# A change to a kernel

A Trainium2 kernel in Tile. Each change is traced through the code before it is run; then its result is given, and at the end why.

## The inputs

From the reference program:

~~~python
D_MODEL = 1024
BATCH = 1
SEQ = 256
DEPTH = 2
GRID_W = 64
CTX_LEN = 256
D_FF = 2816
H_RET = 4
RET_DV = D_MODEL // H_RET
RET_DK = RET_DV // 2
RET_CHUNK = 128
H_DIFF = 8
DIFF_DV = D_MODEL // H_DIFF
DIFF_DH = DIFF_DV // 2
Q_BLOCK = 128
ROPE_BASE = 10000.0
RET_DECAY_EXP0 = 5.0
EPS = 1e-6
N_MOD = 9
SPLIT_SIZES = (H_RET * RET_DK, H_RET * RET_DK, H_RET * RET_DV, H_RET * RET_DV,
               H_DIFF * 2 * DIFF_DH, H_DIFF * 2 * DIFF_DH, H_DIFF * DIFF_DV, 2 * D_MODEL)
SPLIT_POINTS = tuple(int(v) for v in np.cumsum(SPLIT_SIZES)[:-1])
IN_WIDTH = int(sum(SPLIT_SIZES))
kernel_name = "hybrid_retention_diffattn_dit_block"
_drawn_inputs = setup_inputs
def setup_inputs(seed: int = 0) -> dict:
    key = jax.random.key(seed)
    ks = jax.random.split(key, 15)
    f32 = jnp.float32
    nrm = lambda k, shape, s: s * jax.random.normal(k, shape, f32)
    decay0 = jnp.log(2.0 ** (RET_DECAY_EXP0 + jnp.arange(H_RET, dtype=f32)) - 1.0)
    return {
        "x": nrm(ks[0], (BATCH, SEQ, D_MODEL), 1.0),
        "c": nrm(ks[1], (BATCH, D_MODEL), 1.0),
        "ctx": nrm(ks[2], (BATCH, CTX_LEN, D_MODEL), 1.0),
        "c_ctx": nrm(ks[3], (D_MODEL,), 1.0),
        "w_ada": nrm(ks[4], (DEPTH, D_MODEL, N_MOD * D_MODEL), D_MODEL ** -0.5),
        "b_ada": nrm(ks[5], (DEPTH, N_MOD * D_MODEL), 0.02),
        "norm_w": 1.0 + nrm(ks[6], (DEPTH, 6, D_MODEL), 0.02),
        "ffn_w_in": nrm(ks[7], (DEPTH, 2, D_MODEL, 2 * D_FF), D_MODEL ** -0.5),
        "ffn_w_out": nrm(ks[8], (DEPTH, 2, D_FF, D_MODEL), D_FF ** -0.5),
        "w_in": nrm(ks[9], (DEPTH, D_MODEL, IN_WIDTH), D_MODEL ** -0.5),
        "w_out": nrm(ks[10], (DEPTH, D_MODEL, D_MODEL), D_MODEL ** -0.5),
        "ret_decay_logit": decay0[None, None, :] + nrm(ks[11], (DEPTH, 2, H_RET), 0.1),
        "ret_gn_w": 1.0 + nrm(ks[12], (DEPTH, H_RET * RET_DV), 0.02),
        "diff_lambda": nrm(ks[13], (DEPTH, 4, DIFF_DH), 0.1),
        "diff_subln_w": 1.0 + nrm(ks[14], (DEPTH, DIFF_DV), 0.02),
    }
def setup_inputs(seed=0):
    import zlib
    import numpy as np
    out = dict(_drawn_inputs(seed))
    spreads = {}
    factors = {'ret_gn_w': 5.383, 'diff_lambda': 3.055, 'diff_subln_w': 4.861}
    for name, (base, spread) in spreads.items():
        noise = np.random.default_rng([zlib.crc32(name.encode()), seed]).standard_normal(out[name].shape)
        drawn = base * np.exp(spread * noise) if base else spread * noise
        out[name] = jnp.asarray(drawn.astype(out[name].dtype))
    for name, factor in factors.items():
        out[name] = (out[name] * factor).astype(out[name].dtype)
    return out
~~~

## The kernel

This version passes the check below. Parts that the changes do not touch are left out, as marked.

~~~python
import math
from collections import deque
from contextlib import ExitStack
import numpy as np
import concourse.bass as bass
import concourse.tile as tile
from concourse import mybir
from concourse.masks import make_identity
F32 = mybir.dt.float32
F32R = mybir.dt.float32r
BF16 = mybir.dt.bfloat16
AF = mybir.ActivationFunctionType
ALU = mybir.AluOpType
AX = mybir.AxisListType
P = 128
D = 1024
KD = 8
T = 256
L = 2
FF = 2816
NF = FF // P
HR = 4
HD = 8
EPS = 1e-6
LAT, CTX = 0, 1
LAG = 2
def build(ctx, tc, a):
    nc = tc.nc
    mm = nc.tensor.matmul
    act = nc.scalar.activation
    dve = nc.vector
    pool = nc.gpsimd
    cst = ctx.enter_context(tc.tile_pool(name="cst", bufs=1))
    rawp = ctx.enter_context(tc.tile_pool(name="rawp", bufs=4))
    adap = ctx.enter_context(tc.tile_pool(name="adap", bufs=4))
    wp = ctx.enter_context(tc.tile_pool(name="wp", bufs=5))
    hp = ctx.enter_context(tc.tile_pool(name="hp", bufs=4))
    rp = ctx.enter_context(tc.tile_pool(name="rp", bufs=1))
    t4 = ctx.enter_context(tc.tile_pool(name="t4", bufs=3))
    jp = ctx.enter_context(tc.tile_pool(name="jp", bufs=1))
    t2 = ctx.enter_context(tc.tile_pool(name="t2", bufs=5))
    sm = ctx.enter_context(tc.tile_pool(name="sm", bufs=4))
    lay = ctx.enter_context(tc.tile_pool(name="lay", bufs=1))
    psp = ctx.enter_context(tc.tile_pool(name="psp", bufs=1, space=bass.MemoryType.PSUM))
    drp = ctx.enter_context(tc.tile_pool(name="drp", bufs=3, space=bass.MemoryType.DRAM))
    class Ring:
        def __init__(self, pl, nm, n):
            self.pl, self.nm, self.free, self.of = pl, nm, deque(range(n)), {}
        def get(self, shape, dt=F32):
            i = self.free.popleft()
            t = self.pl.tile(list(shape), dt, tag=f"{self.nm}{i}", name=f"{self.nm}{i}")
            self.of[id(t)] = (i, t)
            return t
        def put(self, *ts):
            for t in ts:
                self.free.append(self.of.pop(id(t))[0])
    banks = Ring(psp, "ps", 8)
    slots = Ring(rp, "r", 15)
    def bank():
        return banks.get([P, 512])
    def slot(shape, dt=F32):
        return slots.get(shape, dt)
    def tmp4(shape, dt=F32):
        return t4.tile(shape, dt, tag="t4", name="t4")
    def tmp2(shape=(P, 512), dt=F32):
        return t2.tile(list(shape), dt, tag="t2", name="t2")
    def small(n, tag):
        return sm.tile([P, n], F32, tag=tag, name=tag)
    def lsmall(n, tag):
        return lay.tile([P, n], F32, tag=tag, name=tag)
    ident = cst.tile([P, P], F32, name="ident")
    make_identity(nc, ident)
    cneg = cst.tile([P, 8], F32, name="cneg")
    pool.memset(cneg, -0.5)
    ccc = cst.tile([P, KD, 2], F32, name="ccc")
    nc.scalar.dma_start(ccc, a["ccc"])
    bada = cst.tile([P, L, 9, 8], F32, name="bada")
    nwc = cst.tile([P, L, 6, 8], F32, name="nwc")
    sel = cst.tile([P, 2], F32, name="sel")
    def wada0(q):
        wt = []
        for z in range(4):
            r = slot([P, 2, 512])
            nc.sync.dma_start(r, a["wada0"][q][:, z * 1024:(z + 1) * 1024])
            wt.append(r)
        return wt
    wts = [wada0(0)]
    pool.dma_start(bada, a["bada"])
    pool.dma_start(nwc, a["nwc"])
    pool.dma_start(sel, a["sel"])
    X = [cst.tile([P, D], F32, name=f"X{t}") for t in range(4)]
    for t in range(2):
        nc.scalar.dma_start(X[t], a["xin"][t])
    rtab = cst.tile([P, 2, 256], F32, name="rtab")
    dtab = cst.tile([P, 2, 256], F32, name="dtab")
    def load(src, halves=(0, 1), pl=rawp, nm="raw"):
        rs = []
        for j in halves:
            r = pl.tile([P, 1024], F32, tag=nm, name=nm)
            nc.sync.dma_start(r, src[:, j * 1024:(j + 1) * 1024])
            rs.append(r)
        return rs
    def split(src, pin=False):
        keep = tc.keep_in_program_order if pin else (lambda z: z)
        w = wp.tile([P, 2, 1024], F32R, tag="w", name="w")
        keep(nc.scalar.copy(w[:, 0, :], src))
        keep(dve.tensor_tensor(out=w[:, 1, :], in0=src, in1=w[:, 0, :], op=ALU.subtract))
        return w
    cs = {}
    def load_cs(conds):
        for c in conds:
            cs[c] = slot([P, D])
            nc.sync.dma_start(cs[c], a["cc"][c].partition_broadcast(P))
            tc.keep_in_program_order(act(cs[c], cs[c], AF.Silu))
    def ada_gen(l, m, out, conds):
        for u in range(4):
            r = load(a["wada"][l, m * 4 + u], pl=adap, nm="ada")
            for j in range(2):
                for c in conds:
                    junk = jp.tile([P, D], BF16, tag="jd", name="jd")
                    dve.tensor_tensor_reduce(
                        out=junk, in0=r[j], in1=cs[c],
                        scale=1.0, scalar=0.0, op0=ALU.mult, op1=ALU.add,
                        accum_out=out[:, c, 2 * u + j:2 * u + j + 1])
            yield
    def pump(g, n=1):
        for _ in range(n):
            if next(g, 1) == 1:
                return
    def conds_of(l, s):
        return (LAT, CTX) if (l < L - 1 or s == 0) else (LAT,)
    def shsc_conds(l, s):
        return (LAT, CTX) if (l < L - 1 or s < 2) else (LAT,)
    def ada_shsc(l, s):
        conds = shsc_conds(l, s)
        sh = small(16, "adar").rearrange("p (c k) -> p c k", c=2)
        sc = small(16, "adar").rearrange("p (c k) -> p c k", c=2)
        A = small(16, "adaA").rearrange("p (c k) -> p c k", c=2)
        B = small(16, "adaB").rearrange("p (c k) -> p c k", c=2)
# ... lines 140 to 157 left out
    def ada_gate(l, s, weight):
        conds = conds_of(l, s)
        G2 = small(16, "adag")
        G = G2.rearrange("p (c k) -> p c k", c=2)
        scr = drp.tile([2, D], F32, tag="scr", name="scr")
        def gen():
# ... lines 164 to 170 left out
            gk = bank()
            nc.tensor.transpose(gk[:n, :P], G2[:, :n], ident)
            rows = sm.tile([16, P], F32, tag="grow", name="grow")
            dve.tensor_copy(rows[:n], gk[:n, :P])
            banks.put(gk)
            pool.dma_start(scr.rearrange("c (k p) -> (c k) p", p=P)[:n], rows[:n])
        def fetch():
            gb = {}
            for c in conds:
                gb[c] = slot([P, D])
                pool.dma_start(gb[c], scr[c].partition_broadcast(P))
            return gb
        return gen(), fetch
    def chain(*gs):
        for g in gs:
            for _ in g:
                yield
    def rstd_of(ss, n, w=1):
        m = small(8, "rm")
        pool.tensor_scalar(out=m[:, :w], in0=ss, scalar1=1.0 / n, scalar2=EPS, op0=ALU.mult, op1=ALU.add)
        r = small(8, "rr")
        pool.tensor_tensor(out=r[:, :w], in0=m[:, :w], in1=cneg[:, :w], op=ALU.pow)
        return r
    def rstd_2(ss):
        m = small(2, "pm")
        pool.tensor_scalar(out=m[:, 0:1], in0=ss[:, 0:1], scalar1=1.0 / D, scalar2=EPS, op0=ALU.mult, op1=ALU.add)
        pool.tensor_scalar(out=m[:, 1:2], in0=ss[:, 1:2], scalar1=1.0 / D, scalar2=m[:, 0:1], op0=ALU.mult, op1=ALU.add)
        r = small(1, "pr")
        pool.tensor_tensor(out=r, in0=m[:, 1:2], in1=cneg[:, 0:1], op=ALU.pow)
        return r
    def norm_xn(c, alloc):
        xs = []
        for j in range(2):
            t = 2 * c + j
            ss = small(2, "ss")
            for hf in range(2):
                junk = jp.tile([P, 512], BF16, tag="ja", name="ja")
                act(junk, X[t][:, hf * 512:(hf + 1) * 512], AF.Square, accum_out=ss[:, hf:hf + 1])
            r = rstd_2(ss)
            xn = alloc([P, D])
            dve.tensor_scalar(out=xn, in0=X[t], scalar1=r, scalar2=None, op0=ALU.mult)
            xs.append(xn)
        return xs
    def norm_q(c, q, xs, AB, h):
        A, B = AB
        bk = bank()
        b = bk.rearrange("p (k n) -> p k n", k=2)
        for kk in range(2):
            k = 2 * q + kk
            for j in range(2):
                nc.tensor.transpose(b[:, kk, j * P:(j + 1) * P], xs[j][:, k * P:(k + 1) * P], ident)
        hf = tmp2([P, 2, 256])
        for kk in range(2):
            k = 2 * q + kk
            act(hf[:, kk, :], b[:, kk, :], AF.Identity, bias=B[:, c, k:k + 1], scale=A[:, c, k:k + 1])
        banks.put(bk)
        hH = h[q][:, :, 0, c * 256:(c + 1) * 256]
        dve.tensor_copy(hH, hf)
        dve.tensor_tensor(out=h[q][:, :, 1, c * 256:(c + 1) * 256], in0=hf, in1=hH, op=ALU.subtract)
    def norm_pair(c, AB, h):
        xs = norm_xn(c, tmp4)
        for q in range(4):
            norm_q(c, q, xs, AB, h)
    def new_h():
        return [hp.tile([P, 2, 2, 512], F32R, tag="h", name="h") for _ in range(4)]
    def start(AB):
        h = new_h()
        norm_pair(LAT, AB, h)
        return h, None
    def post_norm(t, yb, Gb, out=None):
        c = t // 2
        ss = small(2, "ss")
        us = []
        for hf in range(2):
            junk = jp.tile([P, 512], BF16, tag="ja", name="ja")
            act(junk, yb[hf], AF.Square, accum_out=ss[:, hf:hf + 1])
            u = tmp2()
            dve.tensor_tensor(out=u, in0=yb[hf], in1=Gb[c][:, hf * 512:(hf + 1) * 512], op=ALU.mult)
            us.append(u)
            banks.put(yb[hf])
        r = rstd_2(ss)
        for hf in range(2):
            xs = X[t][:, hf * 512:(hf + 1) * 512]
            dve.scalar_tensor_tensor(out=xs, in0=us[hf], scalar=r, in1=xs, op0=ALU.mult, op1=ALU.add)
            if out is not None:
                nc.sync.dma_start(out[t][:, hf * 512:(hf + 1) * 512], xs)
    def mm3(o, wH, wL, xH, xL, start, stop):
        mm(o, lhsT=wH, rhs=xH, start=start, stop=False)
        mm(o, lhsT=wH, rhs=xL, start=False, stop=False)
        mm(o, lhsT=wL, rhs=xH, start=False, stop=stop)
    def fin_w(l, i, f, halves=(0, 1), pin=False):
        return [split(r, pin) for r in load(a["fin"][l, i, f], halves)]
    def fin_part(h, ks, fs, ws, abs_, c0, c1):
        for k in ks:
            for f in fs:
                wt = ws[f][k // 4].rearrange("p s (k n) -> p s k n", k=4)
                for z in range(2):
                    lw = wt[:, :, k % 4, z * P:(z + 1) * P]
                    mm3(abs_[f][z][:, c0:c1], lw[:, 0], lw[:, 1], h[k // 2][:, k % 2, 0, c0:c1],
                        h[k // 2][:, k % 2, 1, c0:c1], k == 0, k == KD - 1)
    def ffn(l, i, st, AB, fetch, pairs, side, nside, after=None, out=None):
        h, begun = st
        def fin_mm(fs, ws, abs_, c0, c1):
            fin_part(h, range(KD), fs, ws, abs_, c0, c1)
        NT = 2 * len(pairs)
        N = 256 * len(pairs)
        g = {}
        def fin_ev(f, ab):
            if f % 2 == 0:
                g[f // 2] = slot([P, 2, 512])
            sg = tmp2()
            act(sg[:, :N], ab[0][:, :N], AF.Silu)
            dve.tensor_tensor(out=g[f // 2][:, f % 2, :N], in0=ab[1][:, :N], in1=sg[:, :N], op=ALU.mult)
            banks.put(*ab)
        f0 = 0
        if begun is not None:
            f0 = len(begun)
            for f in range(f0):
                fin_ev(f, begun[f])
        elif len(pairs) == 2:
            w01 = [fin_w(l, i, 0), fin_w(l, i, 1)]
            ab01 = [[bank(), bank()], [bank(), bank()]]
            fin_mm((0, 1), w01, ab01, 0, 256)
            xs = norm_xn(CTX, tmp4)
            for q in range(4):
                norm_q(CTX, q, xs, AB, h)
            fin_mm((0, 1), w01, ab01, 256, 512)
            for f in range(2):
                fin_ev(f, ab01[f])
            f0 = 2
        load_cs(pairs)
        NP = NF // 2
        done = [0, 0]
        def pump_to_here():
            done[0] += 1
            want = min(nside, -(-done[0] * nside // (NF - f0 + NP - 3)))
            pump(side, want - done[1])
            done[1] = want
        for f in range(f0, NF):
            w = fin_w(l, i, f, pin=False)
            ab = [bank(), bank()]
            fin_mm((0,), [w], [ab], 0, N)
# ... lines 313 to 315 left out
        def fout_w(f2):
            r = load(a["fout"][l, i, f2])
            ws = [split(r[0]), split(r[1])]
            if f2 < NP - 2:
                gt = hp.tile([P, 2, 2, 512], F32R, tag="h", name="gs")
                gs = [gt[:, 0], gt[:, 1]]
            else:
                gs = [slot([P, 2, 512], F32R) for _ in range(2)]
            for j in range(2):
                gsrc = g[f2][:, j, :N]
                nc.scalar.copy(gs[j][:, 0, :N], gsrc)
                dve.tensor_tensor(out=gs[j][:, 1, :N], in0=gsrc, in1=gs[j][:, 0, :N], op=ALU.subtract)
            slots.put(g[f2])
            return ws, gs
        def fout_mm(t, j, ws, gs, start, stop, halves=(0, 1)):
            gH = gs[j][:, 0, t * P:(t + 1) * P]
            gL = gs[j][:, 1, t * P:(t + 1) * P]
            for hf in halves:
                cs_ = slice(hf * 512, (hf + 1) * 512)
                mm3(y[t][hf], gH, gL, ws[j][:, 0, cs_], ws[j][:, 1, cs_], start, stop)
        for f2 in range(NP - 2):
            ws, gs = fout_w(f2)
            for j in range(2):
                for t in range(NT):
                    fout_mm(t, j, ws, gs, f2 == 0 and j == 0, False)
            pump_to_here()
        for _ in side:
            pass
        slots.put(*cs.values())
        cs.clear()
        tail = [fout_w(NP - 2), fout_w(NP - 1)]
        Gb = fetch()
        for t in range(NT):
            for hf in range(2):
                for e in range(2):
                    for j in range(2):
                        fout_mm(t, j, tail[e][0], tail[e][1], False, e == 1 and j == 1, (hf,))
            post_norm(t, y[t], Gb, out)
            if t == 1 and after is not None:
                after()
        slots.put(*tail[0][1], *tail[1][1], *Gb.values())
    def mixer(l, st, AB, fetch, after):
        h = st[0]
        last = l == L - 1
        lam_init = 0.8 - 0.6 * math.exp(-0.3 * l)
        BOTH = (LAT, CTX)
        QP = BOTH if not last else (LAT,)
        NQ = len(QP)
        K = {}
        o, y, M = {}, {}, {}
        gr = lay.tile([P, 4, 4], F32, tag="gr", name="gr")
# ... lines 367 to 370 left out
        def step():
            it = sideq[0]
            if next(it[0], 1) == 1:
                sideq.popleft()
                done.add(it[3])
                return False
            it[2] -= 1
            return True
        def tick():
            clock[0] += 1
            if sideq:
                n = -(-sideq[0][2] // max(1, sideq[0][1] - clock[0]))
                while n > 0 and sideq:
                    step()
                    n -= 1
        def defer(key, gen, within, steps):
            sideq.append([gen, clock[0] + within, steps + 1, key])
        def need(key):
            while key not in done:
                step()
        def flush():
            while pend:
                pend.pop(0)()
        def proj_w(b):
            r = load(a["win"][l, b])
            return [split(r[0]), split(r[1])]
        def proj_c(ws, c, ev):
            b0 = bank()
            bk = b0.rearrange("p (j n) -> p j n", j=2)
            for j in range(2):
                t = 2 * c + j
                for k in range(KD):
                    wt = ws[k // 4].rearrange("p s (k n) -> p s k n", k=4)
                    mm3(bk[:, j], h[k // 2][:, k % 2, 0, t * P:(t + 1) * P], h[k // 2][:, k % 2, 1, t * P:(t + 1) * P],
                        wt[:, 0, k % 4], wt[:, 1, k % 4], k == 0, k == KD - 1)
            flush()
            post = ev(c, bk)
            banks.put(b0)
            if post is not None:
                pend.append(post)
            tick()
        def proj(b, pairs, ev):
            ws = proj_w(b)
            for c in pairs:
                proj_c(ws, c, ev)
        def projT(b, pairs, ev):
            ws = proj_w(b)
            for c in pairs:
                projT_c(ws, c, ev)
        def projT_c(ws, c, ev):
            b0 = bank()
            bk = b0.rearrange("p (j n) -> p j n", j=2)
            cs_ = slice(c * 256, (c + 1) * 256)
            for j in range(2):
                js = slice(j * P, (j + 1) * P)
                for k in range(KD):
                    wt = ws[k // 4].rearrange("p s (k n) -> p s k n", k=4)
                    mm3(bk[:, j], wt[:, 0, k % 4, js], wt[:, 1, k % 4, js], h[k // 2][:, k % 2, 0, cs_],
                        h[k // 2][:, k % 2, 1, cs_], k == 0, k == KD - 1)
            flush()
            ev(c, bk)
            banks.put(b0)
            tick()
        def rotate(b, tab, half):
            q, w = tmp2([P, 2, 256]), tmp2([P, 2, 256])
            dve.tensor_tensor(out=q, in0=b, in1=tab[:, 0].unsqueeze(1).broadcast_to([P, 2, 256]), op=ALU.mult)
            for p0 in range(0, P, half):
                p1 = p0 ^ half
                dve.tensor_tensor(out=w[p0:p0 + half], in0=b[p1:p1 + half],
                                  in1=tab[p0:p0 + half, 1].unsqueeze(1).broadcast_to([half, 2, 256]), op=ALU.mult)
            dve.tensor_tensor(out=q, in0=q, in1=w, op=ALU.add)
            return q
        def ev_ret(H, Lo, scale):
            def ev(c, b):
                q = rotate(b, rtab, 64) if c == LAT else b
                sl = slice(c * 256, (c + 1) * 256)
                act(H[:, :, sl], q, AF.Copy, scale=scale)
                dve.scalar_tensor_tensor(out=Lo[:, :, sl], in0=q, scalar=scale, in1=H[:, :, sl],
                                         op0=ALU.mult, op1=ALU.subtract)
            return ev
        def ev_diff(H, Lo):
            def ev(c, b):
                q = rotate(b, dtab, 32) if c == LAT else b
                sl = slice(c * 256, (c + 1) * 256)
                for m in range(2):
                    own, oth = slice(64 * m, 64 * m + 64), slice(64 - 64 * m, 128 - 64 * m)
                    nc.scalar.copy(H[m][own, :, sl], q[own])
                    dst = H[m][oth, :, sl] if Lo is None else Lo[m][own, :, sl]
                    dve.tensor_tensor(out=dst, in0=q[own], in1=H[m][own, :, sl], op=ALU.subtract)
                    if Lo is not None:
                        nc.scalar.copy(H[m][oth, :, sl], q[own])
                        nc.scalar.copy(Lo[m][oth, :, sl], Lo[m][own, :, sl])
            return ev
        def ev_V(dst):
            def ev(c, b):
                nc.scalar.copy(dst[:, 2 * c:2 * c + 2, :], b)
            return ev
        def ev_V2(H, Lo):
            def ev(c, b):
                nc.scalar.copy(H[:, 2 * c:2 * c + 2, :], b)
                dve.tensor_tensor(out=Lo[:, 2 * c:2 * c + 2, :], in0=b, in1=H[:, 2 * c:2 * c + 2, :], op=ALU.subtract)
            return ev
        def mixer_consts():
            r = {}
            sub = lay.tile([P, P], F32, tag="sub", name="sub")
# ... lines 476 to 485 left out
            lex = lsmall(2, "lex")
            tc.keep_in_program_order(act(lex, lsum, AF.Exp))
            nlam = lsmall(1, "nlam")
            dve.scalar_tensor_tensor(out=nlam, in0=lex[:, 1:2], scalar=-lam_init, in1=lex[:, 0:1],
# ... lines 490 to 497 left out
            dz = lsmall(8, "dz")
            tc.keep_in_program_order(act(dz, dx, AF.Exp))
            dn = lsmall(8, "dn")
            dve.tensor_scalar(out=dn, in0=dz, scalar1=2.0, scalar2=None, op0=ALU.add)
# ... lines 502 to 520 left out
        def diff_attn(u, KH, KL, Q, dv):
# ... lines 522 to 552 left out
            def weigh(c, k0, NK, tt, hh, e):
# ... lines 554 to 572 left out
                if u not in o:
                    o[u] = slot([P, 4, 256])
                for tt in range(2):
                    for hh in range(2):
                        dve.scalar_tensor_tensor(out=o[u][:, 2 * c + tt, hh * P:(hh + 1) * P],
                                                 in0=ob[:, tt, hh * P:(hh + 1) * P],
                                                 scalar=r[:, 2 * tt + hh:2 * tt + hh + 1], in1=K["sub"],
                                                 op0=ALU.mult, op1=ALU.mult)
                banks.put(obs[c])
            for c in QP:
                k0, NK = (0, 512) if c == LAT else (256, 256)
                for tt in range(2):
                    for hh in range(2):
                        if len(lag) == LAG:
                            weigh(*lag.popleft())
                        lag.append((c, k0, NK, tt, hh, score(c, k0, NK, 2 * c + tt, hh)))
                        yield
            while lag:
                weigh(*lag.popleft())
                yield
            slots.put(*KH, *KL, *Q, dv)
        def ret_decay(hd):
            lg, lgn, lg256 = K["lg"], K["lgn"], K["lg256"]
            gnb = lay.tile([P, 256], F32, tag="gnb", name="gnb")
            pool.dma_start(gnb, a["gnw"][l, hd * 256:(hd + 1) * 256].partition_broadcast(P))
            tc.keep_in_program_order(
                dve.tensor_scalar(out=gnb, in0=gnb, scalar1=0.25, scalar2=None, op0=ALU.mult))
            f_, b_ = slice(hd, hd + 1), slice(4 + hd, 5 + hd)
            W = lay.tile([P, 2, 384], F32, tag="W", name="W")
            strip = tmp2([P, 384])
# ... lines 603 to 607 left out
            dve.tensor_tensor(out=u, in0=u, in1=u2, op=ALU.add)
            act(u, u, AF.Exp)
            dve.scalar_tensor_tensor(out=W[:, 0], in0=strip, scalar=0.0, in1=u, op0=ALU.is_equal, op1=ALU.add)
            u2 = tmp2([P, 384])
            act(u2, strip, AF.Exp, bias=lg256[:, b_], scale=lgn[:, b_])
            act(W[:, 1], strip, AF.Exp, bias=lg256[:, f_], scale=lg[:, f_])
            dve.tensor_tensor(out=W[:, 1], in0=W[:, 1], in1=u2, op=ALU.add)
            return W, gnb
        def ret_head(hd, W, gnb, kk, qq, vv):
            hl = hd % 2
            for c in QP:
                q0 = c * 256
                kt = (0, 1, 2, 3) if c == LAT else (2, 3)
                AT = []
                for p2 in range(len(kt) // 2):
                    b0 = bank()
                    b = b0.rearrange("p (j n) -> p j n", j=2)
                    z = 0 if (c == CTX or p2 == 0) else 1
                    af = tmp2([P, 2, 256])
                    for jj in range(2):
                        j = kt[2 * p2 + jj]
                        ks, qs = slice(j * P, (j + 1) * P), slice(q0, q0 + 256)
                        mm3(b[:, jj], kk[0][:, hl, ks], kk[1][:, hl, ks], qq[0][:, hl, qs], qq[1][:, hl, qs], True, True)
                        dve.tensor_tensor(out=af[:, jj], in0=b[:, jj], in1=W[:, z, 128 - 128 * jj:384 - 128 * jj],
                                          op=ALU.mult)
                    banks.put(b0)
                    at = tmp4([P, 2, 2, 256], F32R)
                    nc.scalar.copy(at[:, 0], af)
                    dve.tensor_tensor(out=at[:, 1], in0=af, in1=at[:, 0], op=ALU.subtract)
                    AT.append(at)
                yield
                if hd not in y:
                    y[hd] = slot([P, 4, 256])
                yt = y[hd]
                y0 = bank()
# ... lines 643 to 649 left out
                for i in range(2):
# ... lines 651 to 656 left out
                    dve.scalar_tensor_tensor(out=yt[:, t, :], in0=yb[:, i],
                                             scalar=mv[:, i, 0:1], in1=gnb,
                                             op0=ALU.subtract, op1=ALU.mult)
                banks.put(y0)
                yield
            slots.put(*vv)
            if hl:
                slots.put(*kk, *qq)
        def ev_gB(u):
            def ev(c, b):
                th = tmp2([P, 2, 256])
                act(th, b, AF.Tanh, scale=0.5)
                oc = o[u][:, 2 * c:2 * c + 2]
                dve.scalar_tensor_tensor(out=oc, in0=th, scalar=1.0, in1=oc, op0=ALU.add, op1=ALU.mult)
            return ev
        def ev_rg(hd):
            def ev(c, b):
                th = tmp2([P, 2, 256])
                act(th, b, AF.Tanh, scale=0.5)
                dve.scalar_tensor_tensor(out=th, in0=th, scalar=1.0, in1=b, op0=ALU.add, op1=ALU.mult)
                for j in range(2):
                    t = 2 * c + j
                    ys = y[hd][:, t]
                    dve.scalar_tensor_tensor(out=ys, in0=ys, scalar=gr[:, t, hd:hd + 1],
                                             in1=th[:, j], op0=ALU.mult, op1=ALU.mult)
            return ev
        def ev_gA(u):
            def ev(c, b):
                th = tmp2([P, 2, 256])
                act(th, b, AF.Tanh, scale=0.5)
                dve.scalar_tensor_tensor(out=th, in0=th, scalar=1.0, in1=y[u][:, 2 * c:2 * c + 2], op0=ALU.add, op1=ALU.mult)
                dve.tensor_tensor(out=th, in0=th, in1=o[u][:, 2 * c:2 * c + 2], op=ALU.add)
                def post():
                    t0 = bank()
                    tb = t0.rearrange("p (k n) -> p k n", k=2)
                    for j in range(2):
                        for z in range(2):
                            nc.tensor.transpose(tb[:, z, j * P:(j + 1) * P], th[:, j, z * P:(z + 1) * P], ident)
                    for z in range(2):
                        mt = M[2 * u + z]
                        mH = mt[:, 0, c * 256:(c + 1) * 256]
                        nc.scalar.copy(mH, tb[:, z])
                        dve.tensor_tensor(out=mt[:, 1, c * 256:(c + 1) * 256], in0=tb[:, z], in1=mH, op=ALU.subtract)
                    banks.put(t0)
                return post
            return ev
        def diff_blocks(u):
            KH = [slot([P, 2, 512], F32R) for _ in range(2)]
            KL = [slot([P, 2, 512], F32R) for _ in range(2)]
            Q = [slot([P, 2, 512], F32R) for _ in range(2)]
            dv = slot([P, 4, 256])
            ek, eq = ev_diff(KH, KL), ev_diff(Q, None)
            if u == 0:
                wk, wq = proj_w(16), proj_w(12)
                projT_c(wk, LAT, ek)
                norm_pair(CTX, AB, h)
                projT_c(wq, LAT, eq)
                projT_c(wk, CTX, ek)
                if not last:
                    projT_c(wq, CTX, eq)
                K.update(mixer_consts())
            else:
                projT(16 + u, BOTH, ek)
                projT(12 + u, QP, eq)
# ... lines 721 to 724 left out
        def rkq_blocks(z):
            kk = [slot([P, 2, 512], F32R) for _ in range(2)]
            qq = [slot([P, 2, 512], F32R) for _ in range(2)]
            rkq[z] = (kk, qq)
            projT(2 + z, BOTH, ev_ret(kk[0], kk[1], 128 ** -0.5))
            projT(z, QP, ev_ret(qq[0], qq[1], 1.0))
        def rv_block(hd):
            vv = [slot([P, 4, 256], F32R) for _ in range(2)]
            dec = ret_decay(hd)
            proj(4 + hd, BOTH, ev_V2(*vv))
            flush()
            defer(f"r{hd}", ret_head(hd, *dec, *rkq[hd // 2], vv), 1 + NQ, 2 * NQ)
        def gB_block(u):
            need(f"d{u}")
            proj(28 + u, QP, ev_gB(u))
        def merge_blocks(u):
            need(f"r{u}")
            proj(8 + u, QP, ev_rg(u))
            for z in range(2):
                M[2 * u + z] = slot([P, 2, 512], F32R)
            proj(24 + u, QP, ev_gA(u))
            slots.put(o[u], y[u])
        diff_blocks(0)
        rkq_blocks(0)
# ... lines 749 to 765 left out
        rv_block(3)
        gB_block(3)
        merge_blocks(2)
        merge_blocks(3)
        flush()
        NT = 2 * len(QP)
        yb = [[bank(), bank()] for _ in range(NT)]
        def wo_w(u):
            r = load(a["wout"][l, u])
            return [split(r[0]), split(r[1])]
        def wo_mm(t, k, w, start, stop, halves=(0, 1)):
            for hf in halves:
                cs_ = slice(hf * 512, (hf + 1) * 512)
                mm3(yb[t][hf], M[k][:, 0, t * P:(t + 1) * P], M[k][:, 1, t * P:(t + 1) * P],
                    w[:, 0, cs_], w[:, 1, cs_], start, stop)
        n0 = 4 - NQ
        for u in range(n0):
            w = wo_w(u)
            for j in range(2):
                for t in range(NT):
                    wo_mm(t, 2 * u + j, w[j], u == 0 and j == 0, False)
        w = sum((wo_w(u) for u in range(n0, 4)), [])
        Gb = fetch()
        for t in range(NT):
            for hf in range(2):
                for k in range(2 * n0, 8):
                    wo_mm(t, k, w[k - 2 * n0], False, k == 7, (hf,))
            post_norm(t, yb[t], Gb)
            if t == 1:
                after()
        slots.put(*M.values(), *Gb.values())
    def startup():
        A = small(16, "adaA").rearrange("p (c k) -> p c k", c=2)
        B = small(16, "adaB").rearrange("p (c k) -> p c k", c=2)
        AB = (A, B)
        h = new_h()
        cz = lay.tile([P, KD, 32], F32, tag="gnb", name="cz")
        dve.memset(cz, 0.0)
        act(cz[:, :, 0:2], ccc, AF.Silu)
        xs = {}
        fs = range(3)
        ws = [[] for _ in fs]
        abs_ = [[bank(), bank()] for _ in fs]
        for q in range(4):
            wt = wts.pop(0) if wts else wada0(q)
            if q == 0:
                xs[LAT] = norm_xn(LAT, tmp4)
            if q % 2 == 0:
                for f in fs:
                    ws[f] += fin_w(0, 0, f, (q // 2,))
            if q == 0:
                for t in range(2, 4):
                    nc.sync.dma_start(X[t], a["xin"][t])
                xs[CTX] = norm_xn(CTX, slot)
            bk = bank()
            for rnd in range(2):
                for z in range(4):
                    mm(bk[32 * z:32 * z + 32, :], lhsT=cz[:, 2 * z + rnd, :], rhs=wt[z][:, rnd, :],
                       start=rnd == 0, stop=rnd == 1)
            rows = tmp2()
            dve.tensor_copy(rows, bk)
            banks.put(bk)
            slots.put(*wt)
            if q:
                fin_part(h, (2 * q - 2, 2 * q - 1), fs, ws, abs_, 0, 512)
            b2 = bank()
            for j in range(4):
                mm(b2[:, 2 * j:2 * j + 2], lhsT=rows[:, j * P:(j + 1) * P], rhs=sel, start=True, stop=True)
            for c in range(2):
                dk = slice(2 * q, 2 * q + 2)
                bv = b2[:, 0:8].rearrange("p (m d c) -> p m d c", m=2, d=2)
                dve.tensor_tensor(out=B[:, c, dk], in0=bv[:, 0, :, c], in1=bada[:, 0, 0, dk], op=ALU.add)
                dve.tensor_tensor(out=A[:, c, dk], in0=bv[:, 1, :, c], in1=bada[:, 0, 1, dk], op=ALU.add)
                dve.scalar_tensor_tensor(out=A[:, c, dk], in0=A[:, c, dk], scalar=1.0, in1=nwc[:, 0, 0, dk],
                                         op0=ALU.add, op1=ALU.mult)
            banks.put(b2)
            for c in (LAT, CTX):
                norm_q(c, q, xs[c], AB, h)
        slots.put(*xs[CTX])
        fin_part(h, (6, 7), fs, ws, abs_, 0, 512)
        nc.sync.dma_start(rtab, a["rtab"])
        nc.sync.dma_start(dtab, a["dtab"])
        return AB, (h, abs_)
    AB, st0 = startup()
    box = [st0]
    for l in range(L):
        last = l == L - 1
        g0, F0 = ada_gate(l, 0, 0.5)
        gs1, AB1 = ada_shsc(l, 1)
        g1, F1 = ada_gate(l, 1, 1.0)
        gs2, AB2 = ada_shsc(l, 2)
        ffn(l, 0, box.pop(), AB, F0, (LAT, CTX), chain(g0, gs1, g1, gs2), 24,
            after=lambda: box.append(start(AB1)))
        mixer(l, box.pop(), AB1, F1, after=lambda: box.append(start(AB2)))
        g2, F2 = ada_gate(l, 2, 0.5)
        if last:
            ffn(l, 1, box.pop(), AB2, F2, (LAT,), g2, 5, out=a["out"])
        else:
            gs, AB = ada_shsc(l + 1, 0)
            ffn(l, 1, box.pop(), AB2, F2, (LAT, CTX), chain(g2, gs), 13, after=lambda: box.append(start(AB)))
def rope_tables():
    def ang(pos, half):
        inv = (np.float32(10000.0) ** (-np.arange(half, dtype=np.float32) / np.float32(half))).astype(np.float32)
        return (pos.astype(np.float32)[:, None] * inv[None, :]).astype(np.float32)
    t = np.arange(T)
    r = ang(t, 64)
    c, s = np.cos(r), np.sin(r)
    rt = np.stack([np.concatenate([c, c], 1), np.concatenate([-s, s], 1)], 0)
    d = np.concatenate([ang(t // 64, 16), ang(t % 64, 16)], 1)
    c, s = np.cos(d), np.sin(d)
    dt = np.stack([np.concatenate([c, c, c, c], 1), np.concatenate([-s, s, -s, s], 1)], 0)
    def lay(z):
        return np.ascontiguousarray(z.transpose(2, 0, 1), dtype=np.float32)
    return lay(rt), lay(dt)
def strip_table():
    return (np.arange(384)[None, :] - 128 - np.arange(P)[:, None]).astype(np.float32)
def layout(i):
    f = {k: np.asarray(v) for k, v in i.items()}
    a = {}
    a["xin"] = np.concatenate([f["x"][0], f["ctx"][0]], 0).reshape(4, P, D)
    a["ccc"] = np.stack([f["c"][0], f["c_ctx"]], 1).reshape(KD, P, 2).transpose(1, 0, 2)
    a["sel"] = (np.arange(P)[:, None] % 32 == np.arange(2)[None, :]).astype(np.float32)
    a["wada0"] = f["w_ada"][0, :, 0:2 * D].reshape(KD, P, 2, 4, 256).transpose(3, 1, 0, 2, 4).reshape(4, P, 4096)
    a["cc"] = np.stack([f["c"][0], f["c_ctx"]], 0)
    a["wada"] = f["w_ada"].transpose(0, 2, 1).reshape(L, 36, 2, P, D).transpose(0, 1, 3, 2, 4).reshape(L, 36, P, 2 * D)
    a["bada"] = f["b_ada"].reshape(L, 9, 8, P).transpose(3, 0, 1, 2)
    a["nwc"] = f["norm_w"].reshape(L, 6, 8, P).transpose(3, 0, 1, 2)
    a["fin"] = (f["ffn_w_in"].reshape(L, 2, KD, P, 2, NF, P).transpose(0, 1, 5, 3, 2, 4, 6)
                .reshape(L, 2, NF, P, 2048))
    a["fout"] = f["ffn_w_out"].reshape(L, 2, NF // 2, 2, P, D).transpose(0, 1, 2, 4, 3, 5).reshape(L, 2, NF // 2, P, 2048)
    cols = np.arange(8192)
    cols[3072:5120] = cols[3072:5120].reshape(32, 2, 2, 16).transpose(0, 2, 1, 3).reshape(-1)
    a["win"] = f["w_in"][:, :, cols].reshape(L, KD, P, 32, 256).transpose(0, 3, 2, 1, 4).reshape(L, 32, P, 2048)
    a["wout"] = f["w_out"].reshape(L, 4, 2, P, D).transpose(0, 1, 3, 2, 4).reshape(L, 4, P, 2048)
    a["gnw"] = f["ret_gn_w"]
# ... lines 901 to 906 left out
def kernel(**inputs):
# ... lines 908 to 911 left out
    aps = {k: nc.dram_tensor(k + "_dram", v.shape, mybir.dt.from_np(v.dtype), kind="ExternalInput").ap()
           for k, v in arrays.items()}
    aps["out"] = nc.dram_tensor("out_dram", (2, P, D), F32, kind="ExternalOutput").ap()
    with tile.TileContext(nc) as tc:
        with ExitStack() as ctx:
            build(ctx, tc, aps)
    r = run_bass_kernel_spmd(nc, [{k + "_dram": v for k, v in arrays.items()}], core_ids=[0])
    return r.results[0]["out_dram"].reshape(1, T, D)
~~~

## The check

Each version is built for the chip and then run in the instruction-level simulator with its race detector on. The run must end, and the outputs must be finite and agree with the reference within bounds. A version can fail by a data race, a semaphore race, a deadlock, NaN or inf, wrong values, a read of memory that it has not written, or a refusal by the build. The simulator fills memory that was never written with NaN and refuses most reads of bytes that still belong to an earlier tile. Tile gives a tile its slot at its first write; tiles of one tag take their slots in the order in which the code first writes them, while other ready work may be reordered; a deadlock over slots is found when the kernel is built.

## Change 1, to the kernel above

~~~diff
--- before.py
+++ after.py
@@ -77,20 +77,10 @@
     bada = cst.tile([P, L, 9, 8], F32, name="bada")
     nwc = cst.tile([P, L, 6, 8], F32, name="nwc")
     sel = cst.tile([P, 2], F32, name="sel")
-    def wada0(q):
-        wt = []
-        for z in range(4):
-            r = slot([P, 2, 512])
-            nc.sync.dma_start(r, a["wada0"][q][:, z * 1024:(z + 1) * 1024])
-            wt.append(r)
-        return wt
-    wts = [wada0(0)]
     pool.dma_start(bada, a["bada"])
     pool.dma_start(nwc, a["nwc"])
     pool.dma_start(sel, a["sel"])
     X = [cst.tile([P, D], F32, name=f"X{t}") for t in range(4)]
-    for t in range(2):
-        nc.scalar.dma_start(X[t], a["xin"][t])
     rtab = cst.tile([P, 2, 256], F32, name="rtab")
     dtab = cst.tile([P, 2, 256], F32, name="dtab")
     def load(src, halves=(0, 1), pl=rawp, nm="raw"):
@@ -211,14 +201,17 @@
             dve.tensor_scalar(out=xn, in0=X[t], scalar1=r, scalar2=None, op0=ALU.mult)
             xs.append(xn)
         return xs
-    def norm_q(c, q, xs, AB, h):
-        A, B = AB
+    def norm_t(c, q, xs):
         bk = bank()
         b = bk.rearrange("p (k n) -> p k n", k=2)
         for kk in range(2):
             k = 2 * q + kk
             for j in range(2):
                 nc.tensor.transpose(b[:, kk, j * P:(j + 1) * P], xs[j][:, k * P:(k + 1) * P], ident)
+        return bk
+    def norm_m(c, q, bk, AB, h):
+        A, B = AB
+        b = bk.rearrange("p (k n) -> p k n", k=2)
         hf = tmp2([P, 2, 256])
         for kk in range(2):
             k = 2 * q + kk
@@ -227,6 +220,8 @@
         hH = h[q][:, :, 0, c * 256:(c + 1) * 256]
         dve.tensor_copy(hH, hf)
         dve.tensor_tensor(out=h[q][:, :, 1, c * 256:(c + 1) * 256], in0=hf, in1=hH, op=ALU.subtract)
+    def norm_q(c, q, xs, AB, h):
+        norm_m(c, q, norm_t(c, q, xs), AB, h)
     def norm_pair(c, AB, h):
         xs = norm_xn(c, tmp4)
         for q in range(4):
@@ -799,50 +794,92 @@
         B = small(16, "adaB").rearrange("p (c k) -> p c k", c=2)
         AB = (A, B)
         h = new_h()
-        cz = lay.tile([P, KD, 32], F32, tag="gnb", name="cz")
-        dve.memset(cz, 0.0)
-        act(cz[:, :, 0:2], ccc, AF.Silu)
-        xs = {}
         fs = range(3)
         ws = [[] for _ in fs]
         abs_ = [[bank(), bank()] for _ in fs]
-        for q in range(4):
-            wt = wts.pop(0) if wts else wada0(q)
-            if q == 0:
-                xs[LAT] = norm_xn(LAT, tmp4)
-            if q % 2 == 0:
-                for f in fs:
-                    ws[f] += fin_w(0, 0, f, (q // 2,))
-            if q == 0:
-                for t in range(2, 4):
-                    nc.sync.dma_start(X[t], a["xin"][t])
-                xs[CTX] = norm_xn(CTX, slot)
+        wts, xs, raws = {}, {}, {}
+        def wada0(q):
+            wts[q] = []
+            for z in range(4):
+                r = slot([P, 2, 512])
+                nc.sync.dma_start(r, a["wada0"][q][:, z * 1024:(z + 1) * 1024])
+                wts[q].append(r)
+        def fin0(hf):
+            for f in fs:
+                raws[f] = load(a["fin"][0, 0, f], (hf,))[0]
+        def begin(q):
             bk = bank()
             for rnd in range(2):
                 for z in range(4):
-                    mm(bk[32 * z:32 * z + 32, :], lhsT=cz[:, 2 * z + rnd, :], rhs=wt[z][:, rnd, :],
+                    mm(bk[32 * z:32 * z + 32, :], lhsT=cz[:, 2 * z + rnd, :], rhs=wts[q][z][:, rnd, :],
                        start=rnd == 0, stop=rnd == 1)
             rows = tmp2()
             dve.tensor_copy(rows, bk)
             banks.put(bk)
-            slots.put(*wt)
-            if q:
-                fin_part(h, (2 * q - 2, 2 * q - 1), fs, ws, abs_, 0, 512)
+            slots.put(*wts[q])
+            return rows
+        def select(q, rows):
             b2 = bank()
             for j in range(4):
                 mm(b2[:, 2 * j:2 * j + 2], lhsT=rows[:, j * P:(j + 1) * P], rhs=sel, start=True, stop=True)
+            dk = slice(2 * q, 2 * q + 2)
+            bv = b2[:, 0:8].rearrange("p (m d c) -> p m d c", m=2, d=2)
             for c in range(2):
-                dk = slice(2 * q, 2 * q + 2)
-                bv = b2[:, 0:8].rearrange("p (m d c) -> p m d c", m=2, d=2)
                 dve.tensor_tensor(out=B[:, c, dk], in0=bv[:, 0, :, c], in1=bada[:, 0, 0, dk], op=ALU.add)
                 dve.tensor_tensor(out=A[:, c, dk], in0=bv[:, 1, :, c], in1=bada[:, 0, 1, dk], op=ALU.add)
                 dve.scalar_tensor_tensor(out=A[:, c, dk], in0=A[:, c, dk], scalar=1.0, in1=nwc[:, 0, 0, dk],
                                          op0=ALU.add, op1=ALU.mult)
             banks.put(b2)
-            for c in (LAT, CTX):
-                norm_q(c, q, xs[c], AB, h)
-        slots.put(*xs[CTX])
-        fin_part(h, (6, 7), fs, ws, abs_, 0, 512)
+        def part(ks, c0=0, c1=512, fs=fs):
+            fin_part(h, ks, fs, ws, abs_, c0, c1)
+        for t in range(2):
+            nc.sync.dma_start(X[t], a["xin"][t])
+        wada0(0)
+        fin0(0)
+        for t in range(2, 4):
+            nc.sync.dma_start(X[t], a["xin"][t])
+        wada0(1)
+        wada0(2)
+        ET = mybir.EngineType
+        with tc.manual_schedule(engines={nc.tensor.engine, nc.vector.engine, nc.scalar.engine}):
+            cz = lay.tile([P, KD, 32], F32, tag="gnb", name="cz")
+            dve.memset(cz, 0.0)
+            act(cz[:, :, 0:2], ccc, AF.Silu)
+            xs[LAT] = norm_xn(LAT, tmp4)
+            rows = begin(0)
+            tr = norm_t(LAT, 0, xs[LAT])
+            select(0, rows)
+            norm_m(LAT, 0, tr, AB, h)
+            for f in fs:
+                ws[f].append(split(raws[f]))
+            xs[CTX] = norm_xn(CTX, slot)
+            part((0, 1), 0, 256)
+            rows = begin(1)
+            tr = norm_t(CTX, 0, xs[CTX])
+            norm_m(CTX, 0, tr, AB, h)
+            part((0, 1), 256, 512, (0, 1))
+            for q in range(1, 4):
+                if q > 1:
+                    part((2 * q - 4,))
+                select(q, rows)
+                tr = norm_t(LAT, q, xs[LAT])
+                norm_m(LAT, q, tr, AB, h)
+                if q > 1:
+                    part((2 * q - 3,))
+                else:
+                    part((0, 1), 256, 512, (2,))
+                tr = norm_t(CTX, q, xs[CTX])
+                norm_m(CTX, q, tr, AB, h)
+                if q == 1:
+                    fin0(1)
+                    wada0(3)
+                    for f in fs:
+                        ws[f].append(split(raws[f]))
+                if q < 3:
+                    rows = begin(q + 1)
+            slots.put(*xs[CTX])
+            part((4, 5))
+            part((6, 7))
         nc.sync.dma_start(rtab, a["rtab"])
         nc.sync.dma_start(dtab, a["dtab"])
         return AB, (h, abs_)
~~~

### Trace

1. The diff, hunk by hunk.
   - Hunk 1 removes the outer `wada0`, `wts = [wada0(0)]` (ring slots) and the `X[0..1]` loads on the scalar queue.
   - Hunks 2 and 3 split `norm_q` into `norm_t` (bank, four transposes) and `norm_m` (activations into `hf`, tag `t2`, then `h[q]`), with a `norm_q` wrapper.
   - Hunk 4 rewrites `startup`: new `wada0`, `fin0`, `begin`, `select` and `part`; `X` loads on `sync`; three `wada0` sets requested up front; compute placed inside `tc.manual_schedule(engines={tensor, vector, scalar})`. Touched: tags `r0..r14`, `ps0..ps7`, `raw`, `w`, `t2`, `t4`, `gnb`.

2. Names and first writers. `X[0]` and `X[1]` are now written by `nc.sync.dma_start(X[t], a["xin"][t])` before `norm_xn(LAT, tmp4)`; `X[2]` and `X[3]` before `norm_xn(CTX, slot)`. `ccc`, `sel`, `bada` and `nwc` are still loaded earlier in `build`. `raws[f]` is filled by `fin0(0)` before the first splits and by `fin0(1)` before the second. `ET` is unused. Every read has a writer under its own name.

3. Do the 15 ring slots suffice? `wada0(0)`, `(1)` and `(2)` take r0-r3, r4-r7 and r8-r11, leaving 12, 13, 14. `begin(0)` returns 0-3. `xs[CTX]` takes 12 and 13. `begin(1)` returns 4-7. At q=1, `wada0(3)` takes 14, 0, 1, 2. `begin(2)` returns 8-11 and `begin(3)` the last four. The deque is never empty at a `get`, and a reused slot waits only for matmuls of `begin(0)`, which come earlier. The ring closes.

4. Do the 8 banks suffice? `abs_` holds ps0-ps5, leaving [6,7]. `begin(0)` takes 6 and returns it: [7,6]. `norm_t(LAT,0)` takes 7, `select(0)` takes 6 and returns it, `norm_m` returns 7. In loop trips q=1 to 3, `select` returns its bank before `norm_t`, and each `norm_m` returns before the next request. At most two are live beside `abs_`. The reuse of 6 by `select(0)` waits for `dve.tensor_copy(rows, bk)`, which precedes it. This closes.

5. Operands. `norm_t` transposes SBUF into PSUM; `norm_m` reads PSUM on ScalarE and writes SBUF. GpSimd in `rstd_2` touches only SBUF. The `begin` outputs start at partitions 0, 32, 64 and 96. These are the same forms as the removed text, and none gives GpSimd a PSUM operand.

6. Is the accumulation over k right? Before the loop, `part((0, 1), 0, 256)` and `part((0, 1), 256, 512, (0, 1))` run, and at q=1 `part((0, 1), 256, 512, (2,))`. At q=2 the calls are `part((2 * q - 4,))` = k 0 and `part((2 * q - 3,))` = k 1; at q=3, k 2 and 3; then `(4, 5)` and `(6, 7)`. So k=0 and k=1 are issued twice. The second column half's `start` also clears the bits of the whole bank: the Trainium skill's PSUM page says a `first_mm` matmul clears the whole 2 KiB bank, columns 0-255 included.
   Would that leave a doubled or lost term? The later `part((0,))` covers columns 0-511 with `k == 0`, so its first matmul overwrites all 512 columns and sets their bits. From there k=0..7 each accumulate once, and k=7 stops the group. The early products are discarded, so the sums are right. Whether a checker objects to restarting an unfinished group the Trainium skill does not say.

7. Small rings. `t2` (5 bufs) sees rows0, hf, rows1, hf, then hf's with rows2 and rows3 among them; rows1 is read by `select(1)` with one tile first written in between. `t4` (3 bufs) holds the two `xs[LAT]` tiles. `raw` (4 bufs): the first three tiles are consumed by the first splits, so the fifth and sixth loads wait for splits that precede them. All close.

8. Tag `w`: `wp` has `bufs=5`. `split` allocates one `w` tile. The first loop makes f0h0, f1h0 and f2h0; the loop at `if q == 1` makes f0h1, f1h1 and f2h1. That is six tiles for five slots, so f2h1 needs the slot of f0h0. When is f0h0 released? `fin_part` reads `ws[f][k // 4]`, so f0h0 is read for k=0..3, last by `part((2 * q - 3,))` at q=3, k=3.

9. Does the removed code have the same order? It also split the second half (at q=2) before its `fin_part(h, (2, 3), ...)`, six tiles on five slots. There nothing fixed the engines' order, so the sixth split could be issued after the k=2,3 matmuls and the vector work feeding them could pass it. `split` here has `pin=False`, so it does not itself fix the order. The new block does something else: `manual_schedule` names exactly the tensor, vector and scalar engines, and by its name and engine set their order becomes the written order. Its implementation is not printed; this is the one assumption.

10. Follow the written order after f2h1's split.
   - Scalar: `nc.scalar.copy(w[:, 0, :], src)` is the first write of f2h1 and waits for f0h0's release.
   - Vector: the subtract into `w[:, 1, :]` waits for that scalar copy. Behind it stands `dve.tensor_copy(rows, bk)` of `begin(2)`.
   - Tensor: `begin(2)` matmuls, then `part((0,))` at q=2, can run. Next is `select(2, rows)`, whose matmul reads `rows` as `lhsT`, still unwritten.
   - `part((1,))` at q=2 and `part((2,))`, `part((3,))` at q=3 stand behind `select(2)` on the tensor engine.
   So f0h0's release needs k=3, k=3 needs `select(2)`, that needs the `rows` copy, that needs f2h1's subtract, and that needs f0h0's release.

11. Could a line open the cycle? Early `part((0, 1), ...)` calls do not finish f0h0, since k=2 and k=3 come only at q=3. No sixth buffer exists: `bufs=5` is unchanged and each `split` uses the one tag. The DMA queue does not help, as the raw tile is already available. The cycle stays closed on every schedule that keeps the written order.

12. Remaining places. `rtab` and `dtab` loads stay after the block and before the mixer's reads. Parts of `ffn` are left out, but its use of `begun` is printed and unchanged.

13. Weighing: slots, banks, operands and the repeated k accumulation hold. The sixth `w` tile under a fixed engine order forms a cycle through slot release, found while the kernel is built and so met first. The remaining chance rests on `manual_schedule` permitting reordering. The forecast is a deadlock.

Verdict before the run: it deadlocks (chance of passing: 8 in 100).

### Result

The version deadlocked.

~~~text
DeadlockException: Deadlock detected!
Tile gnb_4609 (needed by I-4610, InstDMACopy from kernel.py::592) is waiting for a slot of tag 'gnb' (without tag= or offset=, a tile's tag is its name) of pool 'lay' (bufs=1); all of that tag's slots are held by cz_162.
Tile sub_14478 (needed by I-14479, InstDMACopy from kernel.py::471) is waiting for a slot of tag 'sub' (without tag= or offset=, a tile's tag is its name) of pool 'lay' (bufs=1); all of that tag's slots are held by sub_3352.
Tile dl_14492 (needed by I-14493, InstDMACopy from kernel.py::487) is waiting for a slot of tag 'dl' (without tag= or offset=, a tile's tag is its name) of pool 'lay' (bufs=1); all of that tag's slots are held by dl_3366.
Tile w_398 (needed by I-399, InstTensorCopy from kernel.py::96) is waiting for a slot of tag 'w' (without tag= or offset=, a tile's tag is its name) of pool 'wp' (bufs=5); all of that tag's slots are held by w_221, w_224, w_227, w_392, w_395.
Tile raw_738 (needed by I-739, InstDMACopy from kernel.py::90) is waiting for a slot of tag 'raw' (without tag= or offset=, a tile's tag is its name) of pool 'rawp' (bufs=4); all of that tag's slots are held by raw_382, raw_661, raw_663, raw_736.
Tile ada_875 (needed by I-876, InstDMACopy from kernel.py::90) is waiting for a slot of tag 'ada' (without tag= or offset=, a tile's tag is its name) of pool 'adap' (bufs=4); all of that tag's slots are held by ada_724, ada_726, ada_800, ada_802.
If the tiles on a line above must be live at the same time, raise bufs= for their tag or give some of them another tag.
  line 952, in kernel: with tile.TileContext(nc) as tc:
~~~

## Trying a fix

Steps 8 and 10 found this: w_398 is the sixth `w` tile, w_221 is f0h0, and the five holders fill `bufs=5`. The repair must put f2h1's split behind k=3 in program order; it is first read by `part((4, 5))`. The other waits follow.

~~~diff
--- before.py
+++ after.py
@@ -874,8 +874,9 @@
                     fin0(1)
                     wada0(3)
-                    for f in fs:
+                    for f in fs[:2]:
                         ws[f].append(split(raws[f]))
                 if q < 3:
                     rows = begin(q + 1)
+            ws[2].append(split(raws[2]))
             slots.put(*xs[CTX])
             part((4, 5))
~~~

Only five `w` tiles are first written before k=3. The sixth then waits for matmuls whose inputs all stand earlier, so the cycle opens. No memory is added. `raws[2]` holds one of four `raw` slots longer, but later loads still find the other three and follow in order. The remaining risk is the restarted k=0 group: by the bit rules its sums are right, yet the simulator could object to it. That risk is moderate. Chance of passing: 80 in 100.

The patched version stopped with an error in the simulator.

~~~text
RuntimeError: I-311: start=True matmul into ps0_120 clears the has_written bits of its PSUM bank on partitions 0-127 while an accumulation group is still open there (no stop=True yet): that group's next start=False matmul would overwrite its partial sums instead of accumulating
~~~

### A second try, on top of the first

The build now completes, so the slot cycle is gone; the first patch left standing the accumulation fault that it had hidden. `abs_` takes `ps0` first, so `ps0_120` is f=0's first output bank. `part((0, 1), 0, 256)` opens its group in columns 0-255 and leaves it open, because `stop` comes only at k=7. `part((0, 1), 256, 512, (0, 1))` then issues k=0 with `start=True` in that bank, which is likely I-311. The `(2,)` call repeats the slip for f=2, and the k=0 call at q=2 would restart the groups again. A repair can open each bank's group once and add each k once. The loop and the last two calls already cover k=0 to 7 at full width, so the three early calls only make products that are discarded. Removing them cures every restart.

~~~diff
--- before.py
+++ after.py
@@ -854,9 +854,7 @@
                 ws[f].append(split(raws[f]))
             xs[CTX] = norm_xn(CTX, slot)
-            part((0, 1), 0, 256)
             rows = begin(1)
             tr = norm_t(CTX, 0, xs[CTX])
             norm_m(CTX, 0, tr, AB, h)
-            part((0, 1), 256, 512, (0, 1))
             for q in range(1, 4):
                 if q > 1:
@@ -867,6 +865,4 @@
                 if q > 1:
                     part((2 * q - 3,))
-                else:
-                    part((0, 1), 256, 512, (2,))
                 tr = norm_t(CTX, q, xs[CTX])
                 norm_m(CTX, q, tr, AB, h)
~~~

Each of the six banks now gets one `start=True` matmul, at k=0 over all 512 columns, and one `stop=True` at k=7, with every k once between them. The sixth `w` tile still waits only for k=3 matmuls written earlier, so no cycle returns. No slot or byte is added, and only discarded products are lost. What remains is a fault that the stopped run had not yet reached, in the race detector or the later phases, which is a small risk. Chance of passing: 89 in 100.

The patched version passed the check.

The run confirms that the two patches together pass the check: the slot cycle and the open-group error are both gone. They were not run on a chip. The first patch cures the deadlock; the second removes restarts whose early products were thrown away. What is given up is the early k=0, 1 work, which the change placed between the norm steps. No run tested the three removals one by one. The first try's "must" is too strong: the message also names raising `bufs=`, which was not tried and needs memory for a sixth `w` tile. The removals are not the only mend either: one full-width `part((0, 1))` after `norm_m(CTX, 0, tr, AB, h)`, with the later calls for k=0 and 1 dropped, would also open each group once, and was not run.

## Why change 1 failed

The deadlock is decided by a rule that the fixed engine order brings: an instruction waiting for a slot holds back what stands behind it on its engine. The rule rests on the name and engine set of `manual_schedule`, whose implementation is not printed. Before the change, six tiles were split early too, but `fin_part` for k=2, 3 stood ahead of the matmul that reads `rows`, and it read an `h` tile finished a trip earlier.

The second fault has its own rule. The Trainium skill's page "PSUM — Partial Sum Buffer" says that `first_mm` clears the bits of the whole bank on the quadrants written, not only of the output's columns. A group still open there would overwrite its sum at its next matmul without the flag. Before the change, each of the six `abs_` banks opened its group once, at full width.

On a chip. The build stops while the instructions are being ordered, so no program exists and nothing reaches a chip.

The trace in hindsight. The forecast was right, by the right cause. Steps 8 and 10 decided it.

Step 9 is false in "the vector work feeding them could pass it": k=2, 3 read `h[1]`, written by `norm_q` in trip q=1, before the q=2 splits, so no vector work had to pass.

Step 6 left open whether a checker objects to restarting an unfinished group; the first try's run shows that it does. Step 13 then counts the repeated k accumulation among what holds. By the bit rules the discarded products leave the sums right, but the check refuses the form. The patched version issues each k once over all 512 columns and passes.

Recounted and correct: 15 ring slots, two spare banks, k=0 and 1 issued twice, six `w` tiles. The assumption about `manual_schedule` fits the runs, though no message names it.

To carry over. When a block is put under `manual_schedule`, count the tiles of each tag written up to each point, and check that the read freeing the oldest slot does not stand, on its engine, behind work that waits on an instruction queued after the blocked first write. When an accumulation is cut into column parts, or a k is issued again, check also that no call sets `start` in a bank where a group is still open on the same quadrants.
